# A change to a kernel

A Trainium2 kernel in raw Bass. Each change is traced through the code before it is run; then its result is given, and at the end why.

## The inputs

From the reference program:

~~~python
D_MODEL = 1024
BATCH = 1
SEQ = 256
DEPTH = 2
DEC_BATCH = 8
DEC_SEQ = 4
PAST_LEN = 256
PAGE_SIZE = 128
SSD_EXPAND = 2
D_INNER = SSD_EXPAND * D_MODEL
SSD_HEAD_DIM = 64
SSD_HEADS = D_INNER // SSD_HEAD_DIM
SSD_GROUPS = 8
SSD_HPG = SSD_HEADS // SSD_GROUPS
D_STATE = 128
CONV_WIDTH = 4
CONV_DIM = D_INNER + 2 * SSD_GROUPS * D_STATE
SSD_CHUNK = 128
ATTN_HEAD_DIM = 64
HEADS_PER_GROUP = 4
WINDOWS = (128, 512, 2048)
DILATIONS = (1, 4, 16)
N_DIL_GROUPS = 3
ATTN_HEADS = N_DIL_GROUPS * HEADS_PER_GROUP
ATTN_WIDTH = ATTN_HEADS * ATTN_HEAD_DIM
ATTN_OUT_WIDTH = HEADS_PER_GROUP * ATTN_HEAD_DIM
ATTN_BLOCK = 128
ATTN_SCALE = ATTN_HEAD_DIM ** -0.5
REL_BUCKETS = 32
REL_MAX_DIST = 2048
D_FF = 2816
FFN_RES = 0.5
NORM_EPS = 1e-6
IN_SIZES = (D_INNER, CONV_DIM, SSD_HEADS, ATTN_WIDTH, ATTN_WIDTH, ATTN_WIDTH, D_MODEL, D_MODEL)
IN_WIDTH = D_INNER + CONV_DIM + SSD_HEADS + 3 * ATTN_WIDTH + 2 * D_MODEL
kernel_name = 'hybrid_ssd_dilated_attn_decoder'
~~~

The reference program's inputs, by name, type and shape:

~~~text
x_prompt: float32 [1, 256, 1024]
x_sample: float32 [8, 4, 1024]
cache_kv_w128: float32 [2, 8, 128, 2, 4, 64]
cache_kv_w512: float32 [2, 8, 256, 2, 4, 64]
cache_kv_w2048: float32 [2, 8, 256, 2, 4, 64]
state_conv: float32 [2, 8, 3, 4096]
state_ssm: float32 [2, 8, 32, 64, 128]
rel_bias: float32 [32, 12]
ffn1_norm: float32 [2, 1024]
ffn1_w13: float32 [2, 1024, 5632]
ffn1_w2: float32 [2, 2816, 1024]
mix_norm: float32 [2, 1024]
w_in: float32 [2, 1024, 10528]
conv_w: float32 [2, 4, 4096]
conv_b: float32 [2, 4096]
dt_bias: float32 [2, 32]
a_log: float32 [2, 32]
d_skip: float32 [2, 32]
ssd_norm: float32 [2, 2048]
w_ssd_out: float32 [2, 2048, 1024]
w_attn_out: float32 [2, 256, 1024]
w_o: float32 [2, 1024, 1024]
ffn2_norm: float32 [2, 1024]
ffn2_w13: float32 [2, 1024, 5632]
ffn2_w2: float32 [2, 2816, 1024]
final_norm: float32 [1024]
~~~

## The kernel

This version passes the check below. Parts that the changes do not touch are left out, as marked.

~~~python
from contextlib import ExitStack
import numpy as np
import concourse.bass as bass
from concourse import mybir
F32 = mybir.dt.float32
F32R = mybir.dt.float32r
ALU = mybir.AluOpType
ACT = mybir.ActivationFunctionType
AX = mybir.AxisListType
P = 128
D = 1024
KD = D // P
TP = 256
NB, NT = 8, 4
TS = NB * NT
T = TP + TS
# ... lines 17 to 19 left out
KI = DI // P
CONV = 4096
KC = CONV // P
CW = 4
HEADS = 32
HD = 64
NS = 128
G = 8
HPG = 4
# ... lines 29 to 32 left out
SCALE = HD ** -0.5
# ... lines 34 to 37 left out
C_DT = C_XBC + CONV
C_Q = C_DT + HEADS
C_G = C_Q + 3 * AW
PADDED = CW - 1 + TP + NB * (CW - 1 + NT)
SEQ0 = CW - 1 + TP
RUN = CW - 1 + NT
CONVED = PADDED - (CW - 1)
PITCH = 320
KEYS = (128, 256, 64)
OLD = sum(KEYS)
# ... lines 48 to 53 stand in the diff
OFF_W = RUN * NT
M_W13A = 0
M_W2A = M_W13A + PAIRS_W13
M_QKV = M_W2A + PAIRS_W2
M_XBC = M_QKV + PAIRS_QKV
M_SIDE = M_XBC + PAIRS_XBC
M_G = M_SIDE + PAIRS_SIDE
M_AO = M_G + PAIRS_G
M_SO = M_AO + PAIRS_AO
M_WO = M_SO + PAIRS_SO
# ... lines 64 to 79 left out
assert XBC_START + sum(XBC_KEYS + XBC_SOFTMAX + XBC_VALUES + XBC_PROMPT) == KC
SIDE_TILES = 3 * G
# ... lines 82 to 136 left out
    def __init__(self, sem, per, credit=0):
        self.sem, self.per, self.credit = sem, per, credit
    def at(self, layer, n):
        return layer * self.per + (n + self.credit)
def trunk(nc, x_prompt, x_sample, cache_kv_w128, cache_kv_w512, cache_kv_w2048, state_conv, state_ssm,
          rel_bias, ffn1_norm, ffn1_w13, ffn1_w2, mix_norm, w_in, conv_w, conv_b, dt_bias, a_log,
          d_skip, ssd_norm, w_ssd_out, w_attn_out, w_o, ffn2_norm, ffn2_w13, ffn2_w2, final_norm,
          c_square, c_small, c_pick, c_line, c_line_mask, c_hot, c_mask, c_delta,
          y_prompt, y_sample, kv0_prompt, kv1_prompt, kv2_prompt, conv_prompt, ssm_prompt,
          kv0_sample, kv1_sample, kv2_sample, conv_sample, ssm_sample):
    DEPTH = w_in.shape[0]
# ... lines 148 to 153 stand in the diff
    def place(name, shape, dt=F32, at=None):
        size = 4 * int(np.prod(shape[1:]))
        size += -size % 32
        if at is None:
            at = cursor[0]
            cursor[0] += size
        assert at + size <= 229344, (name, at + size)
        return nc.alloc_sbuf_tensor_at(name, shape, dt, offset=at)
    raw = [place(f"w_raw{s}", [P, UNIT]) for s in range(2)]
    w_hi = [place(f"w_hi{s}", [P, UNIT], F32R) for s in range(2)]
# ... lines 164 to 173 left out
    attn_at = cursor[0]
    attn = place("attn", [P, 2, T])
    silu_z = place("silu_z", [P, 2, T], at=attn_at)
# ... lines 177 to 181 left out
    ident, ones, tri, sgt = (square[:, n, :] for n in range(4))
    tri_sel_s, sel_s, tri_s, sgt_s = (small[:, 0:TS + NB], small[:, TS:TS + NB], small[:, 0:TS],
                                      small[:, TS + NB:2 * TS + NB])
    sgt_4 = small[:, 2 * TS + NB:]
    vec_a = place("vec_a", [P, P])
    vec_b = place("vec_b", [80, P])
    conv_wt = place("conv_wt", [P, CW * KC])
    vecs = place("vecs", [P, 80])
    V_CONVB, V_F1, V_MIX, V_F2, V_SSD, V_FIN = 0, 32, 40, 48, 56, 72
    rows3 = place("rows3", [P, 3, HEADS])
    a_head = place("a_head", [P, HEADS])
    skip = place("skip", [P, KI])
    eps = place("eps", [P, 1])
# ... lines 195 to 200 stand in the diff
    dt_w = [place(f"dt_w{n}", [P, 3, HEADS]) for n in range(3)]
    to_end = place("to_end", [P, 4, HEADS])
    F_AT = cursor[0]
    flat = place("flat", [P, KC, PITCH])
    h_hi = place("h_hi", [P, KF, T], F32R, at=F_AT)
    gates = flat[:, KI:2 * KI, 0:T]
    R1 = cursor[0]
    cursor[0] += 39168
    h_lo = place("h_lo", [P, KF, T], F32R, at=R1)
    qkv = place("qkv", [P, 18, T], at=R1)
    conv_in = place("conv_in", [NB * (CW - 1), CONV], at=R1 + 20736)
    kv_p = place("kv_p", [P, 2, NG, 2, 256], at=R1 + 20736)
    kv_s = place("kv_s", [TS, NG, 2, 256], at=R1 + 20736 + 12288)
    conv_out = place("conv_out", [27, CONV], at=R1)
    y_hi = place("y_hi", [P, KI, T], F32R, at=R1)
    y_lo = place("y_lo", [P, KI, T], F32R, at=R1 + 4 * KI * T)
    R2 = cursor[0]
    class Plan:
        def __init__(self, at):
            self.now = at
        def __call__(self, name, shape, dt=F32):
            size = 4 * int(np.prod(shape[1:]))
            size += -size % 32
            at, self.now = self.now, self.now + size
            return place(name, shape, dt, at=at)
    r = Plan(R2)
    x_in = r("x_in", [P, 2, D])
    xs_in = r("xs_in", [TS, D])
    rf = Plan(R1 + 4 * KF * T)
    lines = rf("lines", [HPG, NG, W_LINE])
    line_mask = rf("line_mask", [HPG, NG, W_LINE])
    rf = Plan(F_AT + 4 * KF * T)
# ... lines 233 to 238 left out
    r = Plan(R2)
# ... lines 240 to 246 left out
    r = Plan(R2)
    kv_in = [r(f"kv_in{n}", [P, 4, 256]) for n in range(KV_BUFS)]
    sc_s = place("sc_s", [P, OLD + NEW], at=r.now)
    k_t = [r(f"k_t{n}", [P, 2, OLD]) for n in range(2)]
    st = place("st", [P, 4, P], at=ao_at)
    st_new = place("st_new", [TS, NG, P], at=ao_at + 4 * 4 * P)
    stat_s = [r(f"stat_s{n}", [P, 1]) for n in range(3)]
    r = Plan(R2)
    sc_p = [r(f"sc_p{n}", [P, NG, 2 * P]) for n in range(2)]
    pt_p = [r(f"pt_p{n}", [P, NG, 2, P]) for n in range(2)]
    stat_p = [[r(f"stat_p{n}_{m}", [P, 1]) for m in range(3)] for n in range(2)]
    acc = place("acc", [P, 2, PADDED], at=R1 + 4 * 12 * T)
    tails = place("tails", [P, KC, 9, CW - 1], at=R1 + 16384)
    assert 4 * KC * 27 + 16384 <= 4 * 18 * T
# ... lines 261 to 275 stand in the diff
    xdt_s = r("xdt_s", [P, 256])
    xdte_s = r("xdte_s", [P, 256])
# ... lines 278 to 286 stand in the diff
    y_sq = place("y_sq", [P, KI, T], at=R2 + 4 * 1152)
    y_rms = place("y_rms", [P, G, T], at=R2 + 4 * 4 * T)
    merged = place("merged", [P, KD, T], at=R2)
    print_free = 229344 - cursor[0]
    assert print_free > 24000
    ps = nc.alloc_psum_tensor("ps", [P, 8, 512], F32)
    with ExitStack() as ctx:
        def sem(name, per, credit=0):
            return Signal(ctx.enter_context(nc.semaphore(name)), per, credit)
        settled = sem("settled", 0)
        const_in = sem("const_in", 0)
        x_in_ready = sem("x_in_ready", 0)
        start_in = sem("start_in", 0)
# ... lines 300 to 322 left out
        u_hi_ready = sem("u_hi_ready", 3 * 4)
        u_ready = sem("u_ready", 3 * 4)
        silu_ready = sem("silu_ready", 2 * PAIRS_W13)
        h_ready = sem("h_ready", 2 * PAIRS_W13)
        conv_state_in = sem("conv_state_in", 16)
        conv_state_turned = sem("conv_state_turned", 1)
        conv_state_ready = sem("conv_state_ready", 1)
        dt_turned = sem("dt_turned", 1)
        dt_exp_asked = sem("dt_exp_asked", 1)
        dt_exp_ready = sem("dt_exp_ready", 1)
# ... lines 333 to 338 stand in the diff
        q_diag_ready = sem("q_diag_ready", 1)
        cache_in = [sem(f"cache_in{n}", 16 * 3 * 2 * NB // KV_BUFS) for n in range(KV_BUFS)]
        k_turned = sem("k_turned", NB)
        k_t_ready = sem("k_t_ready", NB)
        v_used = sem("v_used", NB)
        scores_t_ready = sem("scores_t_ready", 1)
        st_ready = sem("st_ready", 1)
        sc_s_product = sem("sc_s_product", 1)
        max_s_ready = sem("max_s_ready", 1)
        exp_s_ready = sem("exp_s_ready", 1)
# ... lines 349 to 352 left out
        o_s_copied = sem("o_s_copied", 1)
# ... lines 354 to 359 left out
        pt_p_ready = sem("pt_p_ready", 8)
        o_p_ready = sem("o_p_ready", 8)
        attn_ready = sem("attn_ready", 1)
        xbc_first = sem("xbc_first", XBC_UNITS)
        xbc_taken = sem("xbc_taken", KC)
        conv_ready = sem("conv_ready", XBC_UNITS)
        xbc_ready = sem("xbc_ready", XBC_UNITS)
        tails_ready = sem("tails_ready", XBC_UNITS)
        tails_turned = sem("tails_turned", 8)
        tails_copied = sem("tails_copied", 8)
# ... lines 370 to 380 stand in the diff
        h_mid_product = sem("h_mid_product", G)
        h_mid_ready = sem("h_mid_ready", G)
        y_product = sem("y_product", G)
        y_read = sem("y_read", G)
        h_end_ready = sem("h_end_ready", G)
        h_end_out = sem("h_end_out", 16 * G)
        h0_in = [sem(f"h0_in{n}", 16 * len(range(n, KI, 3))) for n in range(3)]
        h0_turned = sem("h0_turned", KI)
        h0_t_ready = sem("h0_t_ready", KI)
        h0_product = sem("h0_product", KI)
        state_product = sem("state_product", G)
        state_read = sem("state_read", 4 * G)
        h_new_ready = sem("h_new_ready", G)
# ... lines 394 to 396 left out
        silu_z_ready = sem("silu_z_ready", G)
        z_used = sem("z_used", G)
# ... lines 399 to 412 left out
        TILE_B, TILE_C = KI, KI + G
# ... lines 414 to 416 left out
        def wait(eng, signal, layer, n):
            eng.wait_ge(signal.sem, signal.at(layer, n))
        def settle(eng):
            eng.sem_inc(settled.sem, 1)
        @block.sync
        def _(sp):
            def unit(s, m, dst, src):
                sp.wait_ge(lo_ready[s].sem, m + 1)
                settle(sp)
# ... lines 426 to 441 left out
            with sp.Fori(0, DEPTH) as l:
                sp.wait_ge(vec_turned.sem, l + 1)
                settle(sp)
# ... lines 445 to 454 left out
                settle(sp)
                for n, v in enumerate((dt_bias, a_log, d_skip)):
                    sp.dma_start(rows3[:, n, :], v[bass.ds(l, 1)].broadcast_to((P, HEADS)))\
# ... lines 458 to 469 left out
                settle(sp)
# ... lines 471 to 473 left out
                def cache(n):
# ... lines 475 to 481 left out
                    settle(sp)
# ... lines 483 to 507 left out
                        xbc(n)
                        n += 1
                tiles += sum(XBC_SOFTMAX)
                for count in XBC_VALUES:
                    while n < min(tiles // 2 + 4, XBC_UNITS):
                        xbc(n)
                        n += 1
                    if b < 2 * NB:
                        cache(b)
                        b += 1
                    tiles += count
# ... lines 519 to 524 stand in the diff
                         columns(w_in, l, (C_G if gate else C_Z) + 256 * j))
                def states(t):
                    if t >= 3:
                        wait(sp, h_new_out[t % 3], l, 16 * (t // 3))
# ... lines 529 to 541 stand in the diff
                        if n < 2 * PAIRS_SIDE:
                            side(n)
                        else:
                            j = n - 2 * PAIRS_SIDE + G // 2
                            unit(n % 2, m + (M_SIDE + n // 2), raw[n % 2][:].rearrange("p (k n) -> p k n", k=KD),
                                 columns(w_in, l, C_G + 256 * j))
                rows(m + M_AO, w_attn_out, l, 0, 1)
                with sp.Fori(0, PAIRS_SO) as i:
                    rows(m + (M_SO + i), w_ssd_out, l, i * 512)
                with sp.Fori(0, PAIRS_WO) as i:
# ... lines 552 to 565 left out
        def _(act):
# ... lines 567 to 569 left out
            def high_unit(s, m):
                act.wait_ge(raw_in[s].sem, m * 16 + 16)
                act.wait_ge(unit_done[s].sem, m + 1)
                act.activation(w_hi[s][:], raw[s][:], ACT.Copy).then_inc(hi_ready[s].sem, 1)
            def norm(l, n, ready, m):
# ... lines 575 to 583 left out
                for part in range(4):
                    tiles = slice(2 * part, 2 * part + 2)
                    wait(act, normed_part, l, 4 * n - 3 + part)
                    act.activation(u_hi[:, tiles], full[:, tiles], ACT.Copy).then_inc(u_hi_ready.sem, 1)
# ... lines 588 to 607 left out
            with act.Fori(0, DEPTH) as l:
# ... lines 609 to 615 left out
                act.activation(dt_fm[:, 0:TP], ps[0:HEADS, 0, 0:TP], ACT.Copy)
                act.activation(dt_fm[:, TP:].rearrange("p (j c) -> p j c", j=4),
                               ps[0:HEADS, 0, TP:T].unsqueeze(1).broadcast_to((HEADS, 4, TS)), ACT.Copy)\
# ... lines 619 to 621 left out
                act.activation(qkv[:, 0:2, :], ps[:, 2:4, 0:T], ACT.Copy).then_inc(evac[1].sem, 1)
                with act.Fori(1, PAIRS_QKV) as i:
                    for s in range(2):
                        high_unit(s, m + (M_QKV + 1 + i))
                        act.wait_ge(unit_done[s].sem, m + (M_QKV + 2 + i))
                        act.activation(qkv[:, bass.ds(i * 4 + (2 * s - 2), 2), :], ps[:, 2 * s:2 * s + 2, 0:T],
                                       ACT.Copy).then_inc(evac[s].sem, 1)
                def xbc_silu(n):
                    wait(act, conv_ready, l, n + 1)
                    tiles = slice(2 * n, 2 * n + 2)
                    act.activation(flat[:, tiles, 0:TP], acc[:, :, 0:TP], ACT.Silu)
                    act.activation(flat[:, tiles, TP:T].rearrange("p t (b c) -> p t b c", c=NT),
                                   acc[:, :, SEQ0:PADDED].rearrange("p t (b c) -> p t b c", c=RUN)
                                   [:, :, :, 0:NT], ACT.Silu).then_inc(xbc_ready.sem, 1)
                def xbc(q):
# ... lines 637 to 641 left out
                    act.activation(flat[:, q, SEQ0:PADDED].rearrange("p (b c) -> p b c", c=RUN)[:, :, CW - 1:],
                                   ps[:, bank, TP:T].rearrange("p (b c) -> p b c", c=NT), ACT.Copy)
                    act.activation(flat[:, q, CW - 1:SEQ0], ps[:, bank, 0:TP], ACT.Copy).then_inc(xbc_taken.sem, 1)
                    if q % 2:
                        high_unit(n % 2, m + (M_XBC + n // 2 + 1))
                        if n:
                            xbc_silu(n - 1)
                    return q + 1
                wait(act, dt_exp_asked, l, 1)
                act.activation(dt_w[0][:], dt_w[1][:], ACT.Exp)
                act.activation(a_head[:], rows3[:, 1, :], ACT.Exp).then_inc(dt_exp_ready.sem, 1)
                q = 0
# ... lines 654 to 661 stand in the diff
                    act.activation(k_t[b % 2][:, 1, :], ps[:, 5 + 2 * (b % 2), 0:OLD], ACT.Copy)\
                        .then_inc(k_t_ready.sem, 1)
                key_tiles(0)
                for b in range(NB):
                    if b + 1 < NB:
                        key_tiles(b + 1)
                    for _ in range(XBC_KEYS[b]):
                        q = xbc(q)
                wait(act, scores_t_ready, l, 1)
                act.activation(st[:, 0:3, :], ps[:, 0, 0:3 * P].rearrange("p (k c) -> p k c", k=3), ACT.Copy)
                act.activation(st[0:64, 3, :], ps[0:64, 0, 3 * P:4 * P], ACT.Copy)
                act.activation(st_new[:], ps[0:TS, 1, 0:3 * P].rearrange("p (k c) -> p k c", k=3), ACT.Copy)\
# ... lines 674 to 677 left out
                act.activation(sc_s[:], sc_s[:], ACT.Exp, bias=stat_s[0][:], accum_out=stat_s[1][:])\
# ... lines 679 to 682 left out
                act.activation(st[:, 0:3, :], ps[:, 4, 0:3 * P].rearrange("p (k c) -> p k c", k=3), ACT.Copy)
                act.activation(st[0:64, 3, :], ps[0:64, 4, 3 * P:4 * P], ACT.Copy)
                act.activation(st_new[:], ps[0:TS, 5, 0:3 * P].rearrange("p (k c) -> p k c", k=3), ACT.Copy)\
# ... lines 686 to 688 left out
                def exponentials(n):
                    k = n % 2 + 1
                    wait(act, max_p_ready, l, n + 1)
                    act.activation(sc_p[n % 2][:, :, 0:k * P], sc_p[n % 2][:, :, 0:k * P], ACT.Exp,
# ... lines 693 to 695 left out
                for n in range(2 * HPG):
# ... lines 697 to 699 left out
                    act.activation(pt_p[n % 2][:, :, 0:k, :].rearrange("p g k c -> p k g c"), src[:, 0:k],
                                   ACT.Copy).then_inc(pt_p_ready.sem, 1)
# ... lines 702 to 707 left out
                for n in range(8):
                    wait(act, tails_turned, l, n + 1)
                    act.activation(conv_out[:, n * 512:(n + 1) * 512], ps[0:27, n, :], ACT.Copy)\
                        .then_inc(tails_copied.sem, 1)
                def side(q):
# ... lines 713 to 716 left out
                    else:
                        wait(act, side_first, l, n + 1)
                    if not gate and not half and j:
                        wait(act, z_used, l, j)
                    dst = gates[:, 2 * j + half, :] if gate else silu_z[:, half, :]
                    act.activation(dst, ps[:, SIDE_BANK, 0:T], ACT.Copy).then_inc(side_taken.sem, 1)
                    if half and not gate:
                        act.drain()
                        act.activation(silu_z[:], silu_z[:], ACT.Silu).then_inc(silu_z_ready.sem, 1)
                def side_high(q):
# ... lines 727 to 743 stand in the diff
                    for n in range(2):
                        last = act.activation(b_diag[:, n, :], ps[:, 7, 256:384], ACT.Copy, scale=pick[:, n:n + 1])
                    last.then_inc(b_ready.sem, 1)
                    if g and g % 2 == 0:
                        side_high(3 * g - 1)
                    side(3 * g)
                    wait(act, h_mid_product, l, g + 1)
                    act.activation(h_mid[:], ps[:, 7, 0:256], ACT.Copy).then_inc(h_mid_ready.sem, 1)
                    if g % 2:
                        side_high(3 * g)
# ... lines 754 to 756 left out
                    act.activation(h_end[:], ps[:, 7, 256:512].rearrange("p (t n) -> p t n", t=2), ACT.Copy)\
                        .then_inc(h_end_ready.sem, 1)
                    for t in range(2):
                        wait(act, h0_turned, l, 2 * g + t + 1)
                        act.activation(h0_t[:], ps[:, 4:6, :].rearrange("p k (b c) -> p (k b) c", c=P), ACT.Copy)\
# ... lines 762 to 765 left out
                side_high(3 * G - 1)
                wait(act, z_used, l, G)
                for n in (3, 2, 1, 0):
# ... lines 769 to 771 left out
                    act.activation(y_sq[:, 4 * n:4 * n + 4, :], flat[:, 4 * n:4 * n + 4, 0:T], ACT.Square)\
# ... lines 773 to 796 left out
            for c in range(2):
                last = act.activation(y_out[:, c, :].rearrange("p (k c) -> p k c", k=2),
                                      ps[:, 2 * c:2 * c + 2, :], ACT.Copy)
            last.then_inc(end_copied.sem, 1)
        @block.vector
        def _(dve):
            def low_unit(s, m):
                dve.wait_ge(hi_ready[s].sem, m + 1)
                dve.tensor_tensor(w_lo[s][:], raw[s][:], w_hi[s][:].bitcast(F32), ALU.subtract)\
# ... lines 806 to 809 left out
            def split(hi, lo, src):
# ... lines 811 to 813 left out
                return dve.tensor_tensor(lo, src, hi.bitcast(F32), ALU.subtract)
# ... lines 815 to 820 left out
            def norm(l, n, gain):
                def low_part(part):
                    tiles = slice(2 * part, 2 * part + 2)
                    wait(dve, u_hi_ready, l, 4 * n - 3 + part)
                    dve.tensor_tensor(u_lo[:, tiles], full[:, tiles], u_hi[:, tiles].bitcast(F32), ALU.subtract)\
# ... lines 826 to 869 left out
            with dve.Fori(0, DEPTH) as l:
# ... lines 871 to 884 left out
                bias3 = rows3[:, 0, :].unsqueeze(1).broadcast_to((P, 3, HEADS))
                dve.tensor_copy(dt_raw[:], ps[:, 4, 0:3 * HEADS].rearrange("p (c h) -> p c h", c=3))
                for half in range(2):
                    h = slice(64 * half, 64 * half + 64)
# ... lines 889 to 915 left out
                dve.scalar_tensor_tensor(out=da[:], in0=dt[:], scalar=-1.0,
                                         in1=a_head[:].unsqueeze(1).broadcast_to((P, 3, HEADS)),
                                         op0=ALU.mult, op1=ALU.mult).then_inc(da_ready.sem, 1)
                for half in range(2):
                    h = slice(64 * half, 64 * half + 64)
                    last = dve.tensor_copy(q_diag[h, :, :, NT * half:NT * half + NT],
                                           qkv[h, 0:6, TP:T].rearrange("p t (b q) -> p t b q", q=NT))
                last.then_inc(q_diag_ready.sem, 1)
                wait(dve, conv_state_turned, l, 1)
                dve.memset(flat[:, :, 0:CW - 1], 0.0)
                for t in range(0, KC, 16):
                    last = dve.tensor_copy(flat[:, t:t + 16, SEQ0:PADDED].rearrange("p t (b c) -> p t b c", c=RUN)
# ... lines 928 to 938 left out
                def xbc(n):
# ... lines 940 to 942 left out
                    dve.tensor_copy(tails[:, 2 * n:2 * n + 2], flat[:, 2 * n:2 * n + 2, TP:TP + 9 * RUN]
# ... lines 944 to 947 left out
                    for w in range(CW):
                        for t in range(2):
                            tile = 2 * n + t
                            src, dst = flat[:, tile, w:w + CONVED], acc[:, t, 0:CONVED]
# ... lines 952 to 968 left out
                dve.drain()
                dve.tensor_reduce(stat_s[2][:], sc_s[:], AX.X, ALU.max)
                dve.drain()
                dve.tensor_scalar(stat_s[0][:], stat_s[2][:], -1.0, None, ALU.mult).then_inc(max_s_ready.sem, 1)
                wait(dve, exp_s_ready, l, 1)
                dve.reciprocal(stat_s[2][:], stat_s[1][:])
                dve.drain()
                dve.tensor_scalar(sc_s[:], sc_s[:], stat_s[2][:], None, ALU.mult).then_inc(p_s_ready.sem, 1)
                done = (XBC_START + sum(XBC_KEYS)) // 2
                left = sum(XBC_PROMPT) // 2 + 1
# ... lines 979 to 984 stand in the diff
                        src = ps[h, 6 + pair, 0:64].rearrange("p (b c) -> p b c", b=NB)
                        last = dve.tensor_copy(attn[h, pair, TP:T].rearrange("p (b q) -> p b q", q=NT),
                                               src[:, :, NT * half:NT * half + NT])
                last.then_inc(o_s_copied.sem, 1)
                wait(dve, bias_in, 0, 16 * 12)
                def scores(n):
                    i, c, k = n // 2, n % 2, n % 2 + 1
                    bias = bias_p[:].rearrange("p (g i) c -> p g i c", g=NG)[:, :, i, (1 - c) * P:]
                    wait(dve, sc_p_product, l, n + 1)
                    dve.scalar_tensor_tensor(out=sc_p[n % 2][:, 0:2, 0:k * P],
# ... lines 995 to 1011 left out
                def outputs(n):
                    i, c = n // 2, n % 2
                    h = slice(64 * (i % 2), 64 * (i % 2) + 64)
# ... lines 1015 to 1023 left out
                    if n >= 1:
                        outputs(n - 1)
                    if n % 2 and n < 2 * HPG - 1:
                        xbc(XBC_UNITS - left + n // 2)
                outputs(2 * HPG - 1)
                split(ao_hi[:], ao_lo[:], attn[:]).then_inc(attn_ready.sem, 1)
                xbc(XBC_UNITS - 1)
                wait(dve, to_end_ready, l, 1)
                wait(dve, kv_out, l, 16 * 6)
                def times_z(g):
                    wait(dve, silu_z_ready, l, g + 1)
# ... lines 1035 to 1059 stand in the diff
                for g in range(G):
                    heads = slice(HPG * g, HPG * g + HPG)
                    wait(dve, ssd_turned, l, g + 1)
                    if g:
                        wait(dve, state_product, l, g)
                    for c in range(2):
                        dve.tensor_tensor(xdt[:, c, :].rearrange("p (h e) -> p h e", h=HPG),
                                          ps[:, c, 0:256].rearrange("p (h e) -> p h e", h=HPG),
                                          dt[:, c, heads].unsqueeze(2).broadcast_to((P, HPG, HD)), ALU.mult)
                        dve.tensor_tensor(cbm[:, c, :], ps[:, 3, c * P:(c + 1) * P], tri, ALU.mult)
                    dve.tensor_tensor(xdt_s[:].rearrange("p (h e) -> p h e", h=HPG),
                                      ps[:, 1, 256:512].rearrange("p (h e) -> p h e", h=HPG),
                                      dt[:, 2, heads].unsqueeze(2).broadcast_to((P, HPG, HD)), ALU.mult)
                    dve.tensor_tensor(cbm_s[:], ps[0:TS, 3, 256:256 + TS], tri_s, ALU.mult)
                    dve.drain()
                    for n, c in ((0, 0), (1, 1), (2, 0)):
                        dve.tensor_tensor(xdte[:, n, :].rearrange("p (h e) -> p h e", h=HPG),
                                          xdt[:, c, :].rearrange("p (h e) -> p h e", h=HPG),
                                          to_end[:, n, heads].unsqueeze(2).broadcast_to((P, HPG, HD)), ALU.mult)
                    dve.tensor_tensor(xdte_s[:].rearrange("p (h e) -> p h e", h=HPG),
                                      xdt_s[:].rearrange("p (h e) -> p h e", h=HPG),
                                      to_end[:, 3, heads].unsqueeze(2).broadcast_to((P, HPG, HD)), ALU.mult)\
# ... lines 1082 to 1085 left out
                    for c in range(2):
                        dve.tensor_tensor(dec[c][:], dec[c][:], cbm[:, c, :].unsqueeze(1).broadcast_to((P, HPG, P)),
                                          ALU.mult)
                    wait(dve, e_ready, l, g + 1)
                    dve.tensor_tensor(dec_s[:], dec_s[:], cbm_s[:].unsqueeze(1).broadcast_to((TS, HPG, TS)), ALU.mult)\
# ... lines 1091 to 1095 left out
                    dve.tensor_tensor(off_t[:], off, e_off[:], ALU.mult)
# ... lines 1097 to 1099 left out
                    for t in range(2):
                        tile = 2 * g + t
                        d_t = skip[:, tile:tile + 1]
                        dve.scalar_tensor_tensor(out=flat[:, tile, 0:P], in0=flat[:, tile, 0:P], scalar=d_t,
                                                 in1=ps[:, 0, t * P:(t + 1) * P], op0=ALU.mult, op1=ALU.add)
                        dve.scalar_tensor_tensor(out=flat[:, tile, P:TP], in0=flat[:, tile, P:TP], scalar=d_t,
# ... lines 1106 to 1108 left out
                    if g + 1 < G:
# ... lines 1110 to 1114 left out
                    dve.tensor_tensor(off_s[:], old, e_s[:, :, 0:TS], ALU.mult)
# ... lines 1116 to 1118 left out
                    for t in range(2):
                        tile = 2 * g + t
                        last = dve.scalar_tensor_tensor(out=flat[:, tile, TP:T], in0=flat[:, tile, TP:T],
# ... lines 1122 to 1125 left out
                    for j in range(4):
                        for t in range(2):
                            tile = 2 * g + t
                            for b in (2 * j, 2 * j + 1):
                                at = t * 256 + b % 2 * NS
                                last = dve.scalar_tensor_tensor(out=h0[tile % 3][:, b, :], in0=h0[tile % 3][:, b, :],
                                                                scalar=e_s[:, t, TS + b:TS + b + 1],
                                                                in1=ps[:, 4 + j, at:at + NS], op0=ALU.mult,
                                                                op1=ALU.add)
                        last.then_inc(state_read.sem, 1)
                    dve.drain().then_inc(h_new_ready.sem, 1)
                side_low(3 * G - 1)
                dve.drain().then_inc(rows_used.sem, 1)
                times_z(G - 1)
                wait(dve, y_rms_ready, l, 1)
                wait(dve, conv_done_out, l, 32)
                wait(dve, h_end_out, l, 16 * G)
                for n in range(PAIRS_SO):
                    tiles = slice(4 * n, 4 * n + 4)
                    dve.reciprocal(y_rms[:, 2 * n:2 * n + 2], y_rms[:, 2 * n:2 * n + 2])
                    dve.drain()
                    for t in range(4 * n, 4 * n + 4):
                        dve.scalar_tensor_tensor(out=flat[:, t, 0:T], in0=flat[:, t, 0:T],
                                                 scalar=vecs[:, V_SSD + t:V_SSD + t + 1], in1=y_rms[:, t // 2, :],
                                                 op0=ALU.mult, op1=ALU.mult)
                    split(y_hi[:, tiles], y_lo[:, tiles], flat[:, tiles, 0:T]).then_inc(y_ready.sem, 1)
# ... lines 1152 to 1162 left out
                for n in range(2 * PAIRS_WO):
                    tiles = slice(2 * n, 2 * n + 2)
# ... lines 1165 to 1177 left out
        def _(pool):
            def low_unit(s, m):
                pool.wait_ge(hi_ready[s].sem, m + 1)
                pool.tensor_tensor(w_lo[s][:], raw[s][:], w_hi[s][:].bitcast(F32), ALU.subtract)\
# ... lines 1182 to 1190 left out
            for g in range(NG):
                last = pool.tensor_tensor(rel_q[:, g], delta[:], rel4[:, 4 * g:4 * g + 4].unsqueeze(1).unsqueeze(3)
                                          .broadcast_to((P, NB, HPG, NT)), ALU.mult)
# ... lines 1194 to 1205 left out
            with pool.Fori(0, DEPTH) as l:
# ... lines 1207 to 1222 left out
                for g in range(G):
# ... lines 1224 to 1238 left out
        def _(pe):
# ... lines 1240 to 1255 left out
            def panels(l, m0, e0, n, norm=None):
                settle(pe)
# ... lines 1258 to 1325 left out
            for k in range(KD):
                for c in range(2):
                    turn(ps[:, k, c * P:(c + 1) * P], x_in[:, c, k * P:(k + 1) * P])
                last = turn(ps[:, k, TP:T], xs_in[:, k * P:(k + 1) * P])
# ... lines 1330 to 1343 left out
            with pe.Fori(0, DEPTH) as l:
# ... lines 1345 to 1367 left out
                settle(pe)
                for c in range(2):
                    turn(ps[:, 4, c * HEADS:(c + 1) * HEADS], dt_fm[:, c * P:(c + 1) * P])
                turn(ps[:, 4, 2 * HEADS:3 * HEADS], dt_fm[:, TP:]).then_inc(dt_turned.sem, 1)
# ... lines 1372 to 1378 left out
                        last = product(ps[:, XBC_BANK + q % 2, 0:T], s, k * 256 + q % 2 * P, u_hi[:, k, :],
                                       u_lo[:, k, :], k == 0, k == KD - 1)
                    last.then_inc(unit_done[s].sem if q % 2 else xbc_first.sem, 1)
                    return q + 1
                wait(pe, conv_state_in, l, 16)
                settle(pe)
                for t in range(KC):
                    last = turn(ps[:, t // 16, (t % 16) * 24:(t % 16 + 1) * 24], conv_in[:, t * P:(t + 1) * P])
                last.then_inc(conv_state_turned.sem, 1)
                q = 0
# ... lines 1389 to 1394 stand in the diff
                pe.matmul(ps[:, 4, 192:224], ones, da[:, 1, :], start=False, stop=True)
                pe.matmul(ps[:, 4, 224:256], sgt_4, da[0:TS, 2, :], start=True, stop=True)\
                    .then_inc(to_end_product.sem, 1)
                wait(pe, conv_state_ready, l, 1)
                for n in range(9):
                    g, c = n // 3, n % 3
                    if n >= 4:
                        wait(pe, kv_copied, l, n - 3)
                    cols = slice(c * P, (c + 1) * P) if c < 2 else slice(TP, T)
                    for kv in range(2):
# ... lines 1405 to 1438 left out
                for g in range(NG):
                    for pair in range(2):
                        tile = 2 * g + pair
                        out = ps[0:TS, 1, g * P:(g + 1) * P].rearrange("p (b x c) -> p b x c", b=NB, x=2)
                        last = pe.matmul(out[:, :, pair, :], qkv[:, 6 + tile, TP:T], q_diag[:, tile], start=True,
# ... lines 1444 to 1484 left out
                wait(pe, o_s_copied, l, 1)
                def scores(n):
# ... lines 1487 to 1489 left out
                    half = slice(64 * (i % 2), 64 * (i % 2) + 64)
# ... lines 1491 to 1496 left out
                def mix(n):
# ... lines 1498 to 1506 left out
                    half = slice(64 * (i % 2), 64 * (i % 2) + 64)
                    for g in range(NG):
                        for kt in range(k):
                            last = pe.matmul(ps[half, 6 + n % 2, 0:P], kv_p[:, kt, g, 1, i * HD:(i + 1) * HD],
# ... lines 1511 to 1540 left out
                wait(pe, xbc_ready, l, XBC_UNITS)
                wait(pe, tails_copied, l, 8)
                for g in range(G):
                    fb, fc = flat[:, TILE_B + g, :], flat[:, TILE_C + g, :]
                    if g:
                        wait(pe, y_read, l, g)
                    for c in range(2):
                        for t in range(2):
                            turn(ps[:, c, t * P:(t + 1) * P], flat[:, 2 * g + t, c * P:(c + 1) * P])
                    for c in range(3):
# ... lines 1551 to 1574 stand in the diff
                        turn(ps[:, 7, c * P:(c + 1) * P], fb[:, c * P:(c + 1) * P])
                    turn(ps[:, 7, 256:384], four[:, 2].rearrange("p j c -> p (j c)")).then_inc(b_turned.sem, 1)
                    filled = fill(filled, 8)
                    wait(pe, xdt_ready, l, g + 1)
                    wait(pe, b_ready, l, g + 1)
                    pe.matmul(ps[:, 7, 0:256], b_tm[:, 0, :], xdte[:, 0, :], start=True, stop=True)\
                        .then_inc(h_mid_product.sem, 1)
                    wait(pe, m_ready, l, g + 1)
                    for c in range(2):
                        for h in range(HPG):
                            half = slice(64 * (h % 2), 64 * (h % 2) + 64)
                            at = c * 256 + (h // 2) * P
                            pe.matmul(ps[half, 0, at:at + P], xdt[:, c, h * HD:(h + 1) * HD], dec[c][:, h, :],
                                      start=True, stop=True)
                    for h in range(HPG):
                        half = slice(64 * (h % 2), 64 * (h % 2) + 64)
                        at = 320 + (h // 2) * TS
                        pe.matmul(ps[half, 3, at:at + TS], xdt_s[0:TS, h * HD:(h + 1) * HD], dec_s[:, h, :], start=True,
                                  stop=True)
                    wait(pe, h_mid_ready, l, g + 1)
                    for t in range(2):
                        pe.matmul(ps[:, 1, t * P:(t + 1) * P], h_mid[:, t * P:(t + 1) * P], fc[:, P:TP], start=True,
# ... lines 1597 to 1602 left out
                    for t in range(2):
# ... lines 1604 to 1610 left out
                        for b in range(NB):
                            at = 384 + t * TS + b * NT
                            last = pe.matmul(ps[:, 3, at:at + OFF_W], h0_t[:, b, :],
                                             fc[:, TP + b * NT:TP + b * NT + OFF_W], start=True, stop=True)
                        last.then_inc(h0_product.sem, 1)
                    wait(pe, h_end_ready, l, g + 1)
                    for t in range(2):
                        for j in range(4):
                            rows_j = slice(TS * j, TS * j + TS)
# ... lines 1620 to 1623 left out
                wait(pe, y_read, l, G)
                wait(pe, state_read, l, 4 * G)
# ... lines 1626 to 1658 left out
            for k in range(KD):
                last = turn(ps[0:TS, 5 + k // 4, (k % 4) * P:(k % 4 + 1) * P], full[:, k, TP:T])
# ... lines 1661 to 1665 left out
def _outs(depth):
    return [(1, TP, D), (NB, NT, D),
            (depth, 1, 128, 2, 4, HD), (depth, 1, 256, 2, 4, HD), (depth, 1, 256, 2, 4, HD),
            (depth, 1, CW - 1, CONV), (depth, 1, HEADS, HD, NS),
            (depth, NB, NT, 2, 4, HD), (depth, NB, NT, 2, 4, HD), (depth, NB, NT, 2, 4, HD),
            (depth, NB, CW - 1, CONV), (depth, NB, HEADS, HD, NS)]
def build(nc, inputs):
# ... lines 1673 to 1675 left out
    for name, a in given.items():
        arrays[f"in_{name}_dram"] = a
        args.append(nc.dram_tensor(f"in_{name}_dram", a.shape, mybir.dt.from_np(a.dtype), kind="ExternalInput").ap())
    outs = _outs(given["w_in"].shape[0])
    for i, shape in enumerate(outs):
        args.append(nc.dram_tensor(f"out_{i}_dram", shape, F32, kind="ExternalOutput").ap())
# ... lines 1682 to 1690 left out
~~~

## The check

Each version is built for the chip and then run in the instruction-level simulator with its race detector on. The run must end, and the outputs must be finite and agree with the reference within bounds. A version can fail by a data race, a semaphore race, a deadlock, NaN or inf, wrong values, a read of memory that it has not written, or a refusal by the build. The simulator fills memory that was never written with NaN and refuses most reads of bytes that still belong to an earlier tile.

## Change 1, to the kernel above

~~~diff
--- before.py
+++ after.py
@@ -48,6 +48,8 @@
 NEW = NG * TS
 KV_BUFS = 4
 W_LINE = 384
+CS_W = TP + TS + NB
+E_W = P + TS + NB
 UNIT = 2048
 PAIRS_W13, PAIRS_W2, PAIRS_QKV, PAIRS_XBC, PAIRS_SIDE, PAIRS_G = 11, 6, 5, 8, 6, 2
 PAIRS_SO, PAIRS_AO, PAIRS_WO = 4, 1, 2
@@ -148,6 +150,7 @@
     kv_prompt = (kv0_prompt, kv1_prompt, kv2_prompt)
     kv_sample = (kv0_sample, kv1_sample, kv2_sample)
     lines_dram = nc.dram_tensor("bias_lines", (NG * HPG, W_LINE), F32, kind="Internal").ap()
+    decay_dram = nc.dram_tensor("decay_sums", (HEADS, CS_W), F32, kind="Internal").ap()
     SKEWED = P * (W_LINE + 1)
     skewed = nc.dram_tensor("bias_skewed", (NG * HPG, SKEWED), F32, kind="Internal").ap()
     cursor = [16512]
@@ -195,6 +198,8 @@
     warm = place("warm", [P, 1])
     q_diag = place("q_diag", [P, 2 * NG, NB, 2 * NT])
     dt_fm = place("dt_fm", [HEADS, TP + P], at=attn_at)
+    sums_fm = place("sums_fm", [HEADS, CS_W], at=attn_at)
+    sums_tm = place("sums_tm", [P, 3, HEADS])
     dt_raw = place("dt_raw", [P, 3, HEADS])
     dt = place("dt", [P, 3, HEADS])
     da = place("da", [P, 3, HEADS])
@@ -261,15 +266,16 @@
     r = Plan(R2)
     h0 = [r(f"h0_{n}", [P, NB, NS]) for n in range(3)]
     h0_t = r("h0_t", [P, NB, P])
-    a_tri = [r(f"a_tri{n}", [P, HPG, P]) for n in range(2)]
-    xdt = r("xdt", [P, 2, 256])
-    cbm = r("cbm", [P, 2, P])
+    sums = r("sums", [P, HPG, 2, P])
+    e_sums = [r(f"e_sums{n}", [P, 2, E_W]) for n in range(2)]
+    sums_s = r("sums_s", [TS, HPG, TS + NB])
     r = Plan(R1 + 16384)
     dec = [r(f"dec{n}", [P, HPG, P]) for n in range(2)]
     b_tm = r("b_tm", [P, 2, NS])
     xdte = r("xdte", [P, 3, 256])
     e_off = r("e_off", [P, 2, P])
-    a_exp = r("a_exp", [P, 256])
+    xdt = r("xdt", [P, 2, 256])
+    cbm = r("cbm", [P, 2, P])
     h_mid = r("h_mid", [P, 256])
     off_t = r("off_t", [P, 2, P])
     h_end = r("h_end", [P, 2, NS])
@@ -278,9 +284,7 @@
     b_diag = r("b_diag", [P, 2, NS])
     four = r("four", [P, 3, 4, TS])
     cbm_s = r("cbm_s", [TS, TS])
-    a_tri_s = r("a_tri_s", [TS, HPG, TS])
     dec_s = r("dec_s", [TS, HPG, TS])
-    a_exp_s = r("a_exp_s", [TS, 256])
     e_s = r("e_s", [P, 2, TS + NB])
     off_s = r("off_s", [P, 2, TS])
     assert r.now <= R2, r.now - R2
@@ -333,6 +337,8 @@
         da_ready = sem("da_ready", 1)
         to_end_product = sem("to_end_product", 1)
         to_end_ready = sem("to_end_ready", 1)
+        sums_ready = sem("sums_ready", 1)
+        sums_out = sem("sums_out", 16)
         kv_turned = sem("kv_turned", 9)
         kv_copied = sem("kv_copied", 9)
         kv_out = sem("kv_out", 16 * 6)
@@ -370,11 +376,11 @@
         conv_done_out = sem("conv_done_out", 32)
         ssd_turned = sem("ssd_turned", G)
         b_ready = sem("b_ready", G)
-        a_tri_ready = sem("a_tri_ready", G)
+        sums_in = sem("sums_in", 64 * G)
+        seg_ready = sem("seg_ready", G)
+        four_ready = sem("four_ready", G)
         b_turned = sem("b_turned", G)
-        seg_product = sem("seg_product", G)
         dec_ready = sem("dec_ready", G)
-        e_product = sem("e_product", G)
         e_ready = sem("e_ready", G)
         xdt_ready = sem("xdt_ready", G)
         m_ready = sem("m_ready", G)
@@ -519,6 +525,23 @@
                 while n < XBC_UNITS:
                     xbc(n)
                     n += 1
+                def decay_sums(g):
+                    if g:
+                        wait(sp, seg_ready, l, g)
+                    else:
+                        wait(sp, sums_out, l, 16)
+                        wait(sp, o_s_copied, l, 1)
+                    settle(sp)
+                    heads = slice(HPG * g, HPG * g + HPG)
+                    sp.dma_start(sums[:].rearrange("p h c l -> p h (c l)"),
+                                 decay_dram[heads, 0:TP].unsqueeze(0).broadcast_to((P, HPG, TP)))\
+                        .then_inc(sums_in.sem, 16)
+                    sp.dma_start(sums_s[:], decay_dram[heads, TP:].unsqueeze(0).broadcast_to((TS, HPG, TS + NB)))\
+                        .then_inc(sums_in.sem, 16)
+                    for j in range(2):
+                        sp.dma_start(e_sums[g % 2][64 * j:64 * j + 64],
+                                     decay_dram[heads, P:].rearrange("(t j) c -> j t c", j=2)[j:j + 1]
+                                     .broadcast_to((64, 2, E_W))).then_inc(sums_in.sem, 16)
                 def side(n):
                     gate, j = side_unit(n)
                     unit(n % 2, m + (M_SIDE + n // 2), raw[n % 2][:].rearrange("p (k n) -> p k n", k=KD),
@@ -529,13 +552,17 @@
                     settle(sp)
                     src = state_ssm[bass.ds(l, 1), :, 2 * t:2 * t + 2].rearrange("a b h p n -> (a h p) b n")
                     sp.dma_start(h0[t % 3][:], src).then_inc(h0_in[t % 3].sem, 16)
+                decay_sums(0)
                 for n in range(4):
                     side(n)
                 wait(sp, tails_turned, l, 8)
                 wait(sp, xbc_ready, l, XBC_UNITS)
                 for t in range(3):
                     states(t)
+                decay_sums(1)
                 for g in range(G):
+                    if g + 2 < G:
+                        decay_sums(g + 2)
                     for t in range(2 * g + 3, min(2 * g + 5, KI)):
                         states(t)
                     for n in range(3 * g // 2 + 4, (3 * g + 3) // 2 + 4):
@@ -654,8 +681,13 @@
                 for _ in range(XBC_START):
                     q = xbc(q)
                 wait(act, to_end_product, l, 1)
+                act.activation(sums_fm[:], ps[0:HEADS, 7, 0:CS_W], ACT.Copy).then_inc(sums_ready.sem, 1)
+                act.activation(sums_tm[:, 0:2, :], ps[:, 4, 256:320].rearrange("p (c h) -> p c h", c=2), ACT.Copy)
+                act.activation(sums_tm[0:TS, 2, :], ps[0:TS, 4, 320:352], ACT.Copy)
                 act.activation(to_end[:], ps[:, 4, 128:256].rearrange("p (c h) -> p c h", c=4), ACT.Exp)\
                     .then_inc(to_end_ready.sem, 1)
+                wait(act, sums_ready, l, 1)
+                act.dma_start(decay_dram, sums_fm[:]).then_inc(sums_out.sem, 16)
                 def key_tiles(b):
                     wait(act, k_turned, l, b + 1)
                     act.activation(k_t[b % 2][:, 0, :], ps[:, 4 + 2 * (b % 2), 0:OLD], ACT.Copy)
@@ -727,17 +759,16 @@
                     high_unit(q // 2 % 2, m + (M_SIDE + q // 4 + 1))
                 wait(act, kv_out, l, 16 * 6)
                 for g in range(G):
-                    wait(act, seg_product, l, g + 1)
+                    wait(act, seg_ready, l, g + 1)
                     for c in range(2):
-                        last = act.activation(dec[c][:], ps[:, 4 + c, :].rearrange("p (h c) -> p h c", h=HPG), ACT.Exp)
+                        last = act.activation(dec[c][:], dec[c][:], ACT.Exp)
                     last.then_inc(dec_ready.sem, 1)
-                    wait(act, e_product, l, g + 1)
-                    act.activation(dec_s[:], ps[0:TS, 6, 336:464].rearrange("p (h c) -> p h c", h=HPG), ACT.Exp)
-                    act.activation(e_off[:], ps[:, 6, 0:256].rearrange("p (t c) -> p t c", t=2), ACT.Exp)
+                    act.activation(dec_s[:], dec_s[:], ACT.Exp)
+                    wait(act, sums_in, l, 64 * (g + 1))
+                    act.activation(e_off[:], e_sums[g % 2][:, :, 0:P], ACT.Exp)
                     if g:
                         wait(act, state_read, l, 4 * g)
-                    act.activation(e_s[:], ps[:, 6, 256:336].rearrange("p (t c) -> p t c", t=2), ACT.Exp)\
-                        .then_inc(e_ready.sem, 1)
+                    act.activation(e_s[:], e_sums[g % 2][:, :, P:], ACT.Exp).then_inc(e_ready.sem, 1)
                     wait(act, b_turned, l, g + 1)
                     for c in range(2):
                         act.activation(b_tm[:, c, :], ps[:, 7, c * P:(c + 1) * P], ACT.Copy)
@@ -979,6 +1010,7 @@
                 for n in range(done, XBC_UNITS - left):
                     xbc(n)
                 wait(dve, o_s_ready, l, 1)
+                wait(dve, sums_out, l, 16)
                 for pair in range(2):
                     for half in range(2):
                         h = slice(64 * half, 64 * half + 64)
@@ -1035,25 +1067,24 @@
                     rows_y = flat[:, 2 * g:2 * g + 2, 0:T]
                     dve.tensor_tensor(rows_y, rows_y, silu_z[:], ALU.mult).then_inc(z_used.sem, 1)
                 def decays(g):
-                    heads = slice(HPG * g, HPG * g + HPG)
                     if g == 0:
                         wait(dve, xbc_ready, l, XBC_UNITS)
                     else:
                         wait(dve, b_turned, l, g)
+                    dve.tensor_copy(four[:, 0:2], flat[:, 2 * g:2 * g + 2, TP:T].unsqueeze(2).broadcast_to((P, 2, 4, TS)))
+                    dve.tensor_copy(four[:, 2], flat[:, TILE_B + g, TP:T].unsqueeze(1).broadcast_to((P, 4, TS)))\
+                        .then_inc(four_ready.sem, 1)
+                    wait(dve, sums_in, l, 64 * (g + 1))
                     for c in range(2):
                         for h in range(HPG):
-                            dve.tensor_scalar(a_tri[c][:, h, :], tri, da[:, c, HPG * g + h:HPG * g + h + 1], None,
-                                              ALU.mult)
-                    dve.tensor_copy(four[:, 0:2], flat[:, 2 * g:2 * g + 2, TP:T].unsqueeze(2).broadcast_to((P, 2, 4, TS)))
-                    dve.tensor_copy(four[:, 2], flat[:, TILE_B + g, TP:T].unsqueeze(1).broadcast_to((P, 4, TS)))
+                            dve.tensor_scalar(dec[c][:, h, :], sums[:, h, c, :],
+                                              sums_tm[:, c, HPG * g + h:HPG * g + h + 1], 0.0,
+                                              ALU.subtract, ALU.min)
                     for h in range(HPG):
-                        dve.tensor_scalar(a_tri_s[:, h, :], tri_s, da[0:TS, 2, HPG * g + h:HPG * g + h + 1], None,
-                                          ALU.mult)
-                    dve.tensor_copy(a_exp[:].rearrange("p (h e) -> p h e", h=HPG),
-                                    da[:, 1, heads].unsqueeze(2).broadcast_to((P, HPG, HD)))
-                    dve.tensor_copy(a_exp_s[:].rearrange("p (h e) -> p h e", h=HPG),
-                                    da[0:TS, 2, heads].unsqueeze(2).broadcast_to((TS, HPG, HD)))\
-                        .then_inc(a_tri_ready.sem, 1)
+                        last = dve.tensor_scalar(dec_s[:, h, :], sums_s[:, h, 0:TS],
+                                                 sums_tm[0:TS, 2, HPG * g + h:HPG * g + h + 1], 0.0,
+                                                 ALU.subtract, ALU.min)
+                    last.then_inc(seg_ready.sem, 1)
                 def side_low(q):
                     low_unit(q // 2 % 2, m + (M_SIDE + q // 4 + 1))
                 decays(0)
@@ -1389,6 +1420,11 @@
                 for _ in range(XBC_START):
                     q = xbc(q)
                 wait(pe, da_ready, l, 1)
+                for c in range(2):
+                    pe.matmul(ps[0:HEADS, 7, c * P:(c + 1) * P], da[:, c, :], tri, start=True, stop=True)
+                pe.matmul(ps[0:HEADS, 7, TP:CS_W], da[0:TS, 2, :], tri_sel_s, start=True, stop=True)
+                pe.matmul(ps[:, 4, 256:320], tri, da[:, 0:2, :].rearrange("p c h -> p (c h)"), start=True, stop=True)
+                pe.matmul(ps[0:TS, 4, 320:352], tri_s, da[0:TS, 2, :], start=True, stop=True)
                 pe.matmul(ps[:, 4, 128:160], sgt, da[:, 0, :], start=True, stop=True)
                 pe.matmul(ps[:, 4, 160:192], sgt, da[:, 1, :], start=True, stop=True)
                 pe.matmul(ps[:, 4, 192:224], sgt, da[:, 0, :], start=True, stop=False)
@@ -1551,24 +1587,10 @@
                         cols = slice(c * P, (c + 1) * P) if c < 2 else slice(TP, T)
                         n = P if c < 2 else TS
                         pe.matmul(ps[0:n, 3, c * P:c * P + n], fb[:, cols], fc[:, cols], start=True, stop=True)
-                    wait(pe, a_tri_ready, l, g + 1)
+                    wait(pe, four_ready, l, g + 1)
                     for t in range(2):
                         last = turn(ps[:, 1, 256 + t * P:256 + (t + 1) * P], four[:, t].rearrange("p j c -> p (j c)"))
                     last.then_inc(ssd_turned.sem, 1)
-                    if g:
-                        wait(pe, state_read, l, 4 * g - 2)
-                    for c in range(2):
-                        last = pe.matmul(ps[:, 4 + c, :], sgt, a_tri[c][:].rearrange("p h c -> p (h c)"), start=True,
-                                         stop=True)
-                    last.then_inc(seg_product.sem, 1)
-                    if g:
-                        wait(pe, state_read, l, 4 * g - 1)
-                    for t in range(2):
-                        pe.matmul(ps[:, 6, t * P:(t + 1) * P], a_exp[:, t * P:(t + 1) * P], tri, start=True, stop=True)
-                        pe.matmul(ps[:, 6, 256 + t * 40:256 + (t + 1) * 40], a_exp_s[:, t * P:(t + 1) * P],
-                                  tri_sel_s, start=True, stop=True)
-                    pe.matmul(ps[0:TS, 6, 336:464], sgt_s, a_tri_s[:].rearrange("p h c -> p (h c)"), start=True,
-                              stop=True).then_inc(e_product.sem, 1)
                     if g:
                         wait(pe, state_read, l, 4 * g)
                     for c in range(2):
~~~

### Trace

1. Hunks in order.
   - Constants: CS_W = 256+32+8 = 296 and E_W = 168.
   - New DRAM buffer `decay_dram` (32 x 296).
   - `sums_fm` placed at `attn_at`; `sums_tm` gets its own bytes (384 a partition).
   - R2 plan: `a_tri`, `xdt`, `cbm` leave; `sums`, `e_sums[2]`, `sums_s` enter.
   - R1+16384 plan: `a_exp`, `a_tri_s`, `a_exp_s` leave; `xdt`, `cbm` enter.
   - Semaphores: `sums_ready`, `sums_out`, `sums_in`, `seg_ready`, `four_ready` replace `a_tri_ready`, `seg_product`, `e_product`.
   - SP: `decay_sums(g)`, four DMAs a group.
   - ACT: copies out of banks 7 and 4, a DMA to `decay_dram`, and exps that now read SBUF.
   - DVE: a `sums_out` wait; `decays` writes `dec` and `dec_s` itself.
   - PE: five new matmuls; the segment and e matmuls are removed.

2. Arithmetic. `da` times `tri` gives S_l, the sum over k<=l. DVE forms `sums[:, h, c, :]` minus `sums_tm` at row s, so S_l - S_s, clamped by `ALU.min` with 0. For l>=s that equals the old sgt product, because `da` is not positive (a scalar of -1.0 times exp). For l<s the clamp gives 0, exp gives 1, and the multiply by `cbm` (masked by `tri`) removes it. For `e_sums`, "(t j) c -> j t c" places head 2t+j on half j, as the old head layout did. Columns P: are chunk 1, then samples, then totals. The values agree.

3. Space. R1 plan offsets from R1: `dec` 16384..20480, `b_tm` to 21504, `xdte` to 24576, `e_off` to 25600, `xdt` to 27648, `cbm` to 28672, `h_mid` 29696, `off_t` 30720, `h_end` 31744, `xdt_s` 32768, `xdte_s` 33792, `b_diag` 34816, `four` 36352, `cbm_s` 36480, `dec_s` 36992, `e_s` 37312, `off_s` 37568. The limit is 39168, so it fits. The R2 plan ends at 16384+4096+2688+640 = 23808, under the asserted 24000. The cursor total cannot be formed from the printed lines; growth is 384 bytes.

4. Does the DMA into `sums` hit live R2 bytes? `sums` to `sums_s` lie at R2+16384..23808. `sc_p`, `pt_p` and `stat_p` end at 12480, so the prompt softmax is clear. `sc_s`, `k_t` and `stat_s` do lie there; `wait(sp, o_s_copied, l, 1)` follows the sample attention that used them. Closed.

5. `sums_fm` shares bytes with `dt_fm` and `attn`. ACT writes it after `to_end_product`, which PE raises after turning `dt_fm`. The DMA reads it after `sums_ready`, and DVE waits `sums_out` at 16 before writing `attn`. Ordered. The next layer's write of `decay_dram` comes after ACT's `sums_in` wait of 64*8, so every read has landed.

6. Is `sums_in` met by mixed DMAs? Group g+1 is issued only after `seg_ready` g+1, which DVE raises after `sums_in` >= 64*(g+1). All four increments of group g are therefore in before the next four start. No mixing.

7. `e_sums[g % 2]` is rewritten by `decay_sums(g + 2)`, after `seg_ready` g+2, that is after `decays(g+1)`. In printed order DVE passes `wait(dve, e_ready, l, g + 1)` in group g; the call of `decays(g+1)` is in unseen lines, most likely under `if g + 1 < G`, later. ACT has then finished `e_off` and `e_s` of g. With g=0, buffer 0 is refilled after `e_ready` 1. Closed on that placement.

8. Deadlock? Trip g=0 of SP blocks for `decays(1)`, which needs group 0: states 0..2 and four side units are already issued. Trip 1 blocks for `decays(2)`; states 3 and 4 and side unit 4 went out in trip 0. Trip 5 is the last with `decay_sums` (7). No cycle shows.

9. PSUM. The new sums use bank 7 partitions 0..31 and bank 4 columns 256:352. The 192:224 group starts and continues with no other `start` between. ACT reads both before `to_end_ready`. Which banks the kv turns and first key turn use, and on what wait, is in left-out lines; not decided here. The removed `state_read` waits on PE went with writes to banks 4 to 6 that are gone; the wait at 4*g for bank 7 remains.

10. Who owns `dec`'s bytes before its first write? `tails` is placed at R1+16384 and takes 32*27*4 = 3456 bytes, R1+16384..19840. `dec[0]` is 16384..18432 and `dec[1]` 18432..20480, so both overlap `tails`. Previously ACT made the first write of `dec`, after its own loop `wait(act, tails_turned, l, n + 1)` for n 0..7 and after `seg_product` from PE, which issues the turns earlier. Now DVE writes `dec` first, in `decays(0)`.

11. What orders that DVE write after PE's transposes that read `tails`? DVE's path after the last tails write is: `xbc(XBC_UNITS - 1)`, `to_end_ready`, `kv_out`, then in `decays(0)` `xbc_ready` at XBC_UNITS, the `four` copies, `sums_in` at 64, then `dve.tensor_scalar(dec[c][:, h, :], ...)`.
   - `to_end_ready` and `kv_out` come from far earlier work.
   - `xbc_ready` comes from ACT's silu of the last unit, which waits `conv_ready` from DVE; it must precede ACT's `conv_out` copies, since `acc` (R1+13824..16344) lies inside `conv_out`. So it does not follow the `tails_turned` waits.
   - `sums_in` comes from `decay_sums(0)`, which SP issues before `wait(sp, tails_turned, l, 8)`.

   None of these carries PE's completion of the turns.

12. Could another wait carry it indirectly? `four_ready` goes the other way, DVE to PE. The last tails unit is written inside `xbc(15)`, so PE's turn of it cannot precede anything DVE waited on earlier, such as `o_p_ready`. Left-out lines inside `xbc` might hold a wait, but the printed `decays` lines have none on `tails_turned` or `tails_copied`. So a write by DVE into R1+16384 and a read by PE of the same bytes stand unordered, in each layer, at g=0.

13. Later groups: `decays(1)` rewrites `dec` after DVE has consumed bank 0 of group 0, which PE made from `dec`; that is ordered. `xdt` and `cbm` moved over `kv_p` bytes, behind `kv_out` and the o_p results DVE consumed. These hold.

14. Weighing. The forecast is a data race on `dec` over `tails`, DVE against PE, at the first group of the first layer. If the turns happen to finish first the values stay right, but the ordering is absent and a race detector looks for exactly that. The unseen bank choices for the new bank 7 sums are a lesser risk of the same kind.

Verdict before the run: it fails with a data race (chance of passing: 17 in 100).

### Result

The version failed with a data race.

~~~text
RaceCondition: Single-core race (core 0)
WRITE(dec0_148) without proper synchronization with prior op READ(tails_139) which is PE instruction #3255, but this WRITE is only synchronized with PE instructions through #3254.
Prior Instruction I-6460 :  PE Matmult wait:S[attn_ready]>=R[PE_tmp_5142] out=[dt.float32@ps_set:[[4096, 27], [1, 128]]] in=[dt.float32@square_66_set:[[512, 128], [1, 128]], dt.float32@tails_139_set:[[864, 128], [1, 27]]] start_tensor_calc=True stop_tensor_calc=True is_transpose=True tile_size=(128, 32) tile_position=(0, 0) 
Current Instruction I-3216 : DVE TensorScalarPtr wait:S[sums_in]>=R[DVE_tmp_3213] out=[dt.float32@dec0_148_set:[[512, 128], [1, 128]]] in=[dt.float32@sums_144_set:[[1024, 128], [1, 128]], dt.float32@sums_tm_81_set:[[96, 128], [1, 1]], 0] op0=AluOpType.subtract reverse0=False op1=AluOpType.min reverse1=False apply_transpose=False is_tensor_scalar_addr=False is_scalar_tensor_tensor=False is_tensor_tensor_scan=False negate_second_output=False 
~~~

## Trying a fix

Steps 10 and 11 found this fault: `dec0_148` lies over `tails_139`. PE #3255, I-6460, reads 27 columns of `tails` behind `attn_ready`; the DVE write I-3216 waits on `sums_in` and knows PE only through #3254. `decays(0)` needs PE's completion count, `tails_turned` at 8, before its first `dec` write.

~~~diff
--- before.py
+++ after.py
@@ -1070,4 +1070,5 @@
                     if g == 0:
                         wait(dve, xbc_ready, l, XBC_UNITS)
+                        wait(dve, tails_turned, l, 8)
                     else:
                         wait(dve, b_turned, l, g)
~~~

The eighth count follows the last turn of `tails`, so both `dec` tiles are free in every layer. A deadlock is unlikely: DVE has already raised `attn_ready` and run its last `xbc`, and PE reaches `four_ready` only after its `tails_copied` wait. No space or count changes. The remaining risk is a fault that this one hid in later groups, such as the refills of `sums` and `e_sums`, whose order rests partly on left-out lines. Chance of passing: 86 in 100.

The patched version passed the check.

The run confirms that the one wait on `tails_turned` closes the race and that no second fault or deadlock shows in the check; the patched version was not run on a chip. It cures the fault and keeps the whole change. The wait stands before the `four` copies of group 0, which do not touch `tails`, so it orders those after the turns as well. That the eighth count follows the last turn rests on left-out PE lines.

## Why change 1 failed

A write to bytes shared with an older buffer must be ordered after that buffer's last read of those bytes on the other engine. The Trainium skill's overview agrees: engines run in parallel and are ordered only by semaphores. Before the change, ACT's loop of `tails_turned` waits protected `dec`.

Without that order a chip can overwrite `tails` before PE has turned them into PSUM, from where ACT copies them to `conv_out`.

The trace in hindsight. Steps 10 to 12 decided it: the overlap, the lost `tails_turned` order, and each DVE wait that fails to supply it. They name the reported pair. Recounted: 3456 bytes to 19840, plan end 37568, R2 plan end 23808 all stand.

Step 7 and step 13 rested on the unseen place of `decays(g+1)`, step 9 on unseen bank choices, and step 12 allowed for unseen lines in `xbc`; the message settles the last. The patched version keeps the lines of steps 7, 9 and 13, so its pass settles those doubts for the check only. Step 14's lesser risk in bank 7 did not show there.

To carry over. When a buffer that shares bytes with an older one gets its first write from a different engine, list the new writer's waits and check that they place the write, directly or through other engines, after the last use of the older buffer on those bytes; the former writer's waits count only where the new writer is itself ordered after them.
